# A change to a kernel

A Trainium2 kernel in raw Bass. Each change is traced through the code before it is run; then its result is given, and at the end why.

## The inputs

From the reference program:

~~~python
D_MODEL = 1024
BATCH = 1
SEQ = 512
DEPTH = 2
GRID_W = 64
Q_BLOCK = 128
N_BRANCHES = 4
BRANCH_WIDTH = 256
A_Q_HEADS = 4
A_KV_HEADS = 2
A_HEAD_DIM = 64
ROPE_THETA = 10000.0
SSM_HEADS = 4
SSM_HEAD_DIM = 64
SSM_GROUPS = 2
SSM_STATE = 128
SSM_CONV = 5
SSM_CHUNK = 128
DIFF_HEADS = 4
DIFF_QK_DIM = 32
DIFF_V_DIM = 64
REL_BUCKETS = 32
REL_MAX_DIST = 128
SGU_GROUPS = 4
SGU_GROUP_DIM = 64
SGU_CHUNK = 128
N_EXPERTS = 16
EC_CAPACITY = 2
D_FF_EXPERT = 1024
PLE_DIM = 256
EPS = 1e-6
IN_SIZES = (
    A_Q_HEADS * A_HEAD_DIM, A_KV_HEADS * A_HEAD_DIM, A_KV_HEADS * A_HEAD_DIM,
    SSM_HEADS * SSM_HEAD_DIM, SSM_HEADS * SSM_HEAD_DIM,
    SSM_GROUPS * SSM_STATE, SSM_GROUPS * SSM_STATE, SSM_HEADS, SSM_HEADS,
    DIFF_HEADS * 2 * DIFF_QK_DIM, DIFF_HEADS * 2 * DIFF_QK_DIM, DIFF_HEADS * DIFF_V_DIM,
    2 * SGU_GROUPS * SGU_GROUP_DIM,
)
IN_WIDTH = sum(IN_SIZES)
CONV_CH = SSM_HEADS * SSM_HEAD_DIM + 2 * SSM_GROUPS * SSM_STATE
HEAD_DIM = 64
BLOCK = 128
def setup_inputs(seed=0):
    out = dict(first_inputs(seed))
    for name, value in second_inputs(seed + 1).items():
        if name != "x":
            out[name + "_2"] = value
    return out
def setup_inputs(seed=0):
    import zlib
    import numpy as np
    out = dict(_drawn_inputs(seed))
    spreads = {}
    factors = {'g_qnorm': 8.0,
     'g_knorm': 8.0,
     'd_skip': 3.976,
     'g_sgu': 2.807,
     'b_spatial': 2.767,
     'g_ple': 4.825,
     'norm_g_2': 8.0,
     'b_ada_2': 6.608,
     'sinks_2': 64.0,
     'w_br_a_2': 2.898,
     'w_br_b_2': 2.775}
    for name, (base, spread) in spreads.items():
        noise = np.random.default_rng([zlib.crc32(name.encode()), seed]).standard_normal(out[name].shape)
        drawn = base * np.exp(spread * noise) if base else spread * noise
        out[name] = __import__('jax').numpy.asarray(drawn.astype(out[name].dtype))
    for name, factor in factors.items():
        out[name] = (out[name] * factor).astype(out[name].dtype)
    return out
~~~

## The kernel

This version passes the check below. Parts that the changes do not touch are left out, as marked.

~~~python
from contextlib import ExitStack
import math
import numpy as np
import concourse.bass as bass
from concourse import mybir
F32 = mybir.dt.float32
F32R = mybir.dt.float32r
ACT = mybir.ActivationFunctionType
ALU = mybir.AluOpType
AX_X = mybir.AxisListType.X
P = 128
S = 512
NT = S // P
D = 1024
KD = D // P
DEPTH = 2
# ... lines 17 to 20 left out
Z_Z, Z_XBC, Z_DT = 512, 768, 1536
C_Q, C_K, C_V = 1544, 1800, 2056
D_UV = 2312
# ... lines 24 to 29 stand in the diff
    "squares_ready", "var_ready", "root_ready", "rstd_ready", "scaled_by_vector", "scaled_by_scalar",
    "turned", "turned_taken_scalar", "turned_taken_vector",
    "weights_free", "product_ready", "product_taken_scalar", "product_taken_vector", "side_ready",
    "gate_ready", "gate_used", "merged_ready",
    "q_turned", "k_turned", "q_taken", "k_taken", "logits_ready", "logits_taken", "max_ready", "exp_done",
    "probs_ready", "probs_turned", "probs_turned_taken", "output_ready", "output_taken",
    "hi_ready", "lo_ready", "landed_0", "landed_1", "side_landed",
# ... lines 37 to 55 left out
    def add(self, name):
        self.name = name
        self.value = self.counts[name] = self.counts.get(name, 0) + 1
        return 1
def mixer_kernel(nc, a, out):
    with ExitStack() as ctx:
# ... lines 62 to 68 stand in the diff
        T_lo = ctx.enter_context(nc.sbuf_tensor("normed_T_lo", [P, KD, S], F32R))
        spare = nc.alloc_sbuf_tensor_at("spare_weights", [P, 8192], F32, offset=pair_at)
        ring_at = (nc.sbuf_base + 31) // 32 * 32
        W = sb("weight_ring", [P, 12288])
        landing = W[:, 0:4096].rearrange("p (b n) -> p b n", b=2)
        W_hi = nc.alloc_sbuf_tensor_at("weights_hi", [P, 2, 2048], F32R, offset=ring_at + 4 * 4096)
# ... lines 75 to 79 left out
        Zr = sb("projected", [P, NT * IN1])
# ... lines 81 to 86 left out
        R = sb("branches", [P, 7680])
        work_at = (nc.sbuf_base + 31) // 32 * 32
        T = sb("work", [P, 6144])
# ... lines 90 to 93 left out
        small = sb("small", [P, 640])
        PS = ctx.enter_context(nc.psum_tensor("ps", [P, 8, 512], F32))
        ident, ones = consts[:, 0:P], consts[:, P:2 * P]
        tri_le, tri_ge = consts[:, 2 * P:3 * P], consts[:, 3 * P:4 * P]
        neg_lt, neg_ge = consts[:, 4 * P:5 * P], consts[:, 5 * P:6 * P]
        neg_lt_ge = consts[:, 4 * P:6 * P]
        neg_le = consts[:, 6 * P:7 * P]
        iota = consts[:, 7 * P:7 * P + 64]
# ... lines 102 to 109 stand in the diff
        bias_tiles = R[:, 4096:4096 + 4 * 896].rearrange("p (h c) -> p h c", h=4)
        skew = nc.dram_tensor("skew_scratch", (4, P * 1025), F32, kind="Internal").ap()
# ... lines 112 to 118 stand in the diff
            s = signals.stage()
            onehot, rel = T[0:32, 0:1024], small[0:32, 0:4]
            rows = T[0:4, 2048:3072].rearrange("p (b n) -> p b n", b=2)
            with nc.Block() as block:
                @block.sync
                def _(e):
                    e.dma_start(rel, a["rel_bias"]).then_inc(s["inputs_loaded"], 16)
# ... lines 126 to 161 left out
        def turn_to_float32(e, s, n, scale_col=None, bias_col=None):
            for j in range(n):
# ... lines 164 to 166 left out
                dst, src = turned[:, j % 4, :], PS[:, j % 4, :]
# ... lines 168 to 181 left out
                e.scalar_tensor_tensor(T_lo[:, j, :], PS[:, j % 4, :], scale_col[:, j:j + 1], T_hi[:, j, :].bitcast(F32), ALU.mult, ALU.subtract).then_inc(s["lo_ready"], 1)
        def split_turned(e, s, n):
            for j in range(n):
                e.wait_ge(s["turned_taken_scalar"], j + 1)
                e.tensor_copy(T_hi[:, j, :], turned[:, j % 4, :]).then_inc(s["hi_ready"], 1)
                e.wait_ge(s["hi_ready"], j + 1)
                e.tensor_tensor(T_lo[:, j, :], turned[:, j % 4, :], T_hi[:, j, :].bitcast(F32), ALU.subtract).then_inc(s["lo_ready"], 1)
        def exact_products(e, dst, t, slot, kh, width, halves=2):
            w_hi = W_hi[:, slot, 0:4 * width].rearrange("p (k n) -> p k n", k=4)
            w_lo = W_lo[:, slot, 0:4 * width].rearrange("p (k n) -> p k n", k=4)
            for k in range(4):
                for m, (x, w) in enumerate(((T_hi, w_hi), (T_hi, w_lo), (T_lo, w_hi))):
# ... lines 194 to 200 stand in the diff
            with nc.Block() as block:
# ... lines 202 to 227 stand in the diff
                @block.scalar
                def _(e):
                    st = Tally()
                    e.activation(root, ident[:, 0:4], ACT.Sqrt).then_inc(s["scalar_step"], st.add("scalar_step"))
# ... lines 232 to 235 left out
                    e.activation(junk[:, 0:1], ssq[:, 0:1], ACT.Copy).then_inc(s["squares_ready"], 1)
                    e.wait_ge(s["var_ready"], 1)
                    e.activation(root, var, ACT.Sqrt).then_inc(s["root_ready"], 1)
                    e.wait_ge(s["rstd_ready"], 1)
                    for t in range(2, NT):
# ... lines 241 to 253 stand in the diff
                @block.vector
                def _(e):
                    st = Tally()
                    for t in range(2, NT):
                        if t > 2:
                            e.wait_ge(s[st.name], st.value)
                        e.tensor_tensor_reduce(squares, X[:, t, :], X[:, t, :], 1.0, 0.0, ALU.mult, ALU.add, ssq[:, t:t + 1]).then_inc(s["vector_step"], st.add("vector_step"))
# ... lines 261 to 272 left out
                    if ple is not None:
                        e.wait_ge(s["slab_hi"], 1)
                        e.tensor_tensor(W_lo[:, 0, :], landing[:, 0, :], W_hi[:, 0, :].bitcast(F32), ALU.subtract).then_inc(s["slab_lo"], 1)
                    if slabs is not None:
                        e.wait_ge(s["slab_hi"], 1)
                        e.tensor_tensor(ring_lo[:, 0, :], ring_land[:, 0, :], ring_hi[:, 0, :].bitcast(F32), ALU.subtract).then_inc(s["slab_lo"], 1)
# ... lines 279 to 285 stand in the diff
                    e.wait_ge(s["scaled_by_scalar"], 2)
                    e.wait_ge(s["scaled_by_vector"], 2)
                    turn_tensor(e, s, [[U[:, t, k * P:(k + 1) * P] for t in range(NT)] for k in range(KD)], by_scalar=True, free="lo_ready" if bias_col is None else "turned_taken_scalar")
        def split_hi(e, s, kh, width):
            n = 4 * width
            e.activation(W_hi[:, kh, 0:n], landing[:, kh, 0:n], ACT.Copy).then_inc(s["hi_ready"], 1)
        def split_lo(e, s, kh, width):
            n = 4 * width
            e.tensor_tensor(W_lo[:, kh, 0:n], landing[:, kh, 0:n], W_hi[:, kh, 0:n].bitcast(F32), ALU.subtract).then_inc(s["lo_ready"], 1)
        def land(e, s, kh, src, width):
            e.dma_start(landing[:, kh, 0:4 * width].rearrange("p (k n) -> p k n", k=4), src.rearrange("(k p) n -> p k n", p=P)).then_inc(s[f"landed_{kh}"], 16)
        def project_stage(w_dram, col0, chunks, width, total=None):
            s = signals.stage()
            total = total or chunks * width
            Z = z_view(total)
            pairs = chunks // 2
            last = total - width
            def columns_of(i, b, final):
                return slice(last, total) if final else bass.ds(i * (2 * width) + b * width, width)
            with nc.Block() as block:
                @block.sync
                def _(e):
                    signals.zero_other(e)
                    def load(i, b, final=False):
                        for kh in range(2):
                            e.wait_ge(s["lo_ready"], i * 4 + (2 * b + kh + 1))
                            cols = slice(col0 + last, col0 + total) if final else bass.ds(i * (2 * width) + (col0 + b * width), width)
                            land(e, s, kh, w_dram[kh * 512:(kh + 1) * 512, cols], width)
                    with e.Fori(0, pairs - 1) as i:
                        load(i, 0)
# ... lines 316 to 321 stand in the diff
                    def chunk(i, b):
                        for kh in range(2):
                            e.wait_ge(s["lo_ready"], i * 4 + (2 * b + kh + 3))
                            for t in range(NT):
                                if kh == 0:
                                    e.wait_ge(s["product_taken_vector" if t % 2 else "product_taken_scalar"], i * 4 + (2 * b + t // 2 + 1))
                                exact_products(e, PS[:, 4 * b + t, 0:width], t, kh, kh, width).then_inc(s["product_ready"], 1)
# ... lines 329 to 333 left out
                def take(e, i, b, odd, final=False):
                    for t in range(odd, NT, 2):
                        e.wait_ge(s["product_ready"], i * 16 + (8 * b + t + 13))
                        dst, src = Z[:, t, columns_of(i, b, final)], PS[:, 4 * b + t, 0:width]
# ... lines 338 to 364 left out
                    e.sem_inc(s["lo_ready"], 2)
# ... lines 366 to 397 left out
        def conv_stage(l):
            s = signals.stage()
            Z = z_view(IN1)
            cw = small[:, 0:30].rearrange("p (c k) -> p c k", c=6)
            cb = small[:, 32:38]
            sig = T[:, 0:3072].rearrange("p (c n) -> p c n", c=6)
# ... lines 404 to 440 left out
                        e.tensor_scalar(xc[:, c, :], x_pad[:, c, 0:512], cw[:, c, 0:1], cb[:, c:c + 1], ALU.mult, ALU.add).then_inc(s["vector_step"], st.add("vector_step"))
# ... lines 442 to 454 left out
        def decay_stage(l):
            s = signals.stage()
            Z = z_view(IN1)
# ... lines 458 to 461 left out
            spread = W[:, 0:4096].rearrange("p (d t h n) -> p d t h n", d=2, t=NT, h=4)
            pairs = [(d, t) for d in range(2) for t in range(NT)]
            with nc.Block() as block:
# ... lines 465 to 504 left out
                        e.tensor_tensor(v, v, delta[:, t, 4 * d:4 * d + 4].unsqueeze(2).to_broadcast([P, 4, P]), ALU.mult).then_inc(s["pool_ready"], 1)
                @block.vector
                def _(e):
                    st = Tally()
                    e.wait_ge(s["inputs_loaded"], 64)
                    e.tensor_tensor(dtx, Z[:, :, Z_DT:Z_DT + 8], dtb.unsqueeze(1).to_broadcast([P, NT, 8]), ALU.add).then_inc(s["stage_a"], st.add("stage_a"))
                    e.wait_ge(s[st.name], st.value)
                    e.wait_ge(s["stage_b"], 1)
                    e.scalar_tensor_tensor(delta, dtx, 0.0, sp, ALU.max, ALU.add).then_inc(s["vector_step"], st.add("vector_step"))
                    e.wait_ge(s[st.name], st.value)
                    e.scalar_tensor_tensor(dta, delta, -1.0, ea.unsqueeze(1).to_broadcast([P, NT, 8]), ALU.mult, ALU.mult).then_inc(s["stage_c"], st.add("stage_c"))
# ... lines 516 to 521 left out
                        e.tensor_copy(acs[:, d, :, :], PS[:, d, 0:16].rearrange("p (t h) -> p t h", t=NT)).then_inc(s["vector_step"], st.add("vector_step"))
                    e.wait_ge(s[st.name], st.value)
                    for i, (d, t) in enumerate(pairs):
                        e.wait_ge(s["stage_g"], i + 1)
                        rows = PS[:, 2 + i % 4, :].rearrange("p (h n) -> p h n", h=4)
                        last = 0 if d else P - 1
                        e.tensor_copy(r_last[:, d, t, :], rows[:, :, last]).then_inc(s["vector_step"], st.add("vector_step"))
# ... lines 529 to 537 left out
                        e.tensor_tensor(to_end[:, d, :, :], to_end[:, d, :, :], delta[:, :, 4 * d:4 * d + 4], ALU.mult).then_inc(s["vector_step"], st.add("vector_step"))
                    e.wait_ge(s[st.name], st.value)
        def scan_stage(l):
            s = signals.stage()
            Z = z_view(IN1)
# ... lines 543 to 545 left out
            sig = T[:, 1024:2048].rearrange("p (t n) -> p t n", t=NT)
# ... lines 547 to 556 left out
            with nc.Block() as block:
# ... lines 558 to 594 left out
                        e.tensor_tensor(h4(Y[:, t, :]), h4(tok[:, t, 0:256]), spread_h(dskip), ALU.mult).then_inc(s["pool_ready"], 1)
# ... lines 596 to 607 left out
                def _(e):
                    st = Tally()
                    for t in range(NT):
                        both = decay[:, 0, t, :, :]
                        e.tensor_tensor(both, both, decay[:, 1, t, :, :], ALU.add).then_inc(s["vector_step"], st.add("vector_step"))
                        for d in range(2):
                            e.tensor_tensor(h4(xw[:, d, t, :]), h4(tok[:, t, 0:256]), spread_h(to_end[:, d, t, :]), ALU.mult).then_inc(s["vector_step"], st.add("vector_step"))
                        e.wait_ge(s["stage_a"], t + 1)
                        e.wait_ge(s[st.name], st.value)
                        for g in range(2):
                            part = decay[:, 0, t, 2 * g:2 * g + 2, :]
# ... lines 619 to 623 left out
                        e.tensor_copy(prev[:, d, order[1], :], PS[:, 4 + order[0], d * 256:(d + 1) * 256]).then_inc(s["vector_step"], st.add("vector_step"))
# ... lines 625 to 627 left out
                            e.tensor_tensor(h4(tmp), h4(prev[:, d, now, :]), spread_h(r_last[:, d, now, :]), ALU.mult).then_inc(s["vector_step"], st.add("vector_step"))
                            e.wait_ge(s[st.name], st.value)
                            e.tensor_tensor(prev[:, d, nxt, :], tmp, PS[:, 4 + now, d * 256:(d + 1) * 256], ALU.add).then_inc(s["vector_step"], st.add("vector_step"))
                        e.wait_ge(s[st.name], st.value)
                    e.sem_inc(s["stage_d"], 1)
# ... lines 633 to 636 left out
                        e.tensor_tensor(y, y, PS[:, 2 + t // 2, (t % 2) * 256:(t % 2) * 256 + 256], ALU.add).then_inc(s["vector_step"], st.add("vector_step"))
# ... lines 638 to 642 left out
                            e.tensor_tensor(h4(off[:, t, :]), h4(PS[:, 4 + t, d * 256:(d + 1) * 256]), spread_h(acs[:, d, t, :]), ALU.mult).then_inc(s["vector_step"], st.add("vector_step"))
                            e.wait_ge(s[st.name], st.value)
                            e.tensor_tensor(y, y, off[:, t, :], ALU.add).then_inc(s["vector_step"], st.add("vector_step"))
                        e.wait_ge(s[st.name], st.value)
                        e.tensor_tensor(y, y, Z[:, t, Z_Z:Z_Z + 256], ALU.mult).then_inc(s["vector_step"], st.add("vector_step"))
                        e.wait_ge(s[st.name], st.value)
                        e.tensor_tensor(y, y, sig[:, t, :], ALU.mult).then_inc(s["stage_f"], st.add("stage_f"))
# ... lines 650 to 656 left out
                        e.scalar_tensor_tensor(Z[:, t, Z_XBC:Z_XBC + 256], Y[:, t, :], rstd[:, t:t + 1], gain, ALU.mult, ALU.mult).then_inc(s["vector_step"], st.add("vector_step"))
                    e.wait_ge(s[st.name], st.value)
        def embedding_stage(l):
# ... lines 660 to 662 left out
            with nc.Block() as block:
# ... lines 664 to 673 left out
                def _(e):
                    for q in range(2):
                        for kh in range(2):
# ... lines 677 to 682 left out
                            if q and kh == 0:
                                e.wait_ge(s["side_landed"], 16)
                                for t in range(NT):
# ... lines 686 to 688 left out
                                    ins.then_inc(s["side_ready"], 1)
                @block.scalar
                def _(e):
                    def sigmoids(q):
                        for t in range(NT):
                            e.wait_ge(s["product_ready"], 8 * q + 4 + t + 1)
# ... lines 695 to 700 stand in the diff
                    split_hi(e, s, 0, 512)
                    sigmoids(0)
                    e.wait_ge(s["landed_1"], 16)
# ... lines 704 to 706 left out
                def _(e):
# ... lines 708 to 711 left out
                    def add(q):
                        for t in range(NT):
                            d = X[:, t, q * 512:(q + 1) * 512]
                            e.wait_ge(s["exp_done"], NT * q + t + 1)
                            if q:
                                e.wait_ge(s["side_ready"], t + 1)
                            e.tensor_tensor(tmp[:, t, :], sg[:, t, :], PS[:, 4 + t, :], ALU.mult).then_inc(s["gate_used"], st.add("gate_used"))
                            e.wait_ge(s[st.name], st.value)
                            e.tensor_tensor(d, d, tmp[:, t, :], ALU.add).then_inc(s["vector_step"], st.add("vector_step"))
                    split(1, 1)
                    split(2, 0)
                    add(0)
# ... lines 724 to 743 stand in the diff
            mx, sm, inv = (small[:, 4 * i:4 * i + 4] for i in range(3))
            def bc(ap):
                return ap.unsqueeze(2).to_broadcast([P, NT, N_EXP])
            with nc.Block() as block:
# ... lines 748 to 758 stand in the diff
                    e.wait_ge(s["lo_ready"], 1)
                    for k in range(KD):
                        for m, (x, w) in enumerate(((T_hi, router_hi), (T_hi, router_lo), (T_lo, router_hi))):
                            ins = e.matmul(PS[0:N_EXP, 3, :], w[:, k, :], x[:, k, :], start=k == 0 and m == 0, stop=k == KD - 1 and m == 2)
                    ins.then_inc(s["product_ready"], 1)
# ... lines 764 to 774 left out
                    ins.then_inc(s["stage_g"], 1)
                @block.scalar
                def _(e):
                    e.wait_ge(s["product_ready"], 1)
                    e.activation(scores_T, PS[0:N_EXP, 3, :], ACT.Copy).then_inc(s["product_taken_scalar"], 1)
                    e.wait_ge(s["max_ready"], 1)
# ... lines 781 to 798 stand in the diff
                    e.wait_ge(s["stage_a"], 1)
                    scores = PS[:, 0, 0:NT * N_EXP].rearrange("p (t n) -> p t n", t=NT)
                    e.tensor_reduce(mx, scores, AX_X, ALU.max).then_inc(s["vector_step"], st.add("vector_step"))
                    e.wait_ge(s[st.name], st.value)
                    e.tensor_tensor(aff, scores, bc(mx), ALU.subtract).then_inc(s["max_ready"], 1)
                    e.wait_ge(s["exp_done"], 1)
                    e.tensor_reduce(sm, aff, AX_X, ALU.add).then_inc(s["vector_step"], st.add("vector_step"))
# ... lines 806 to 808 left out
                    e.tensor_tensor(aff, aff, bc(inv), ALU.mult).then_inc(s["stage_c"], st.add("stage_c"))
                    e.wait_ge(s["stage_e"], 1)
                    e.tensor_copy(left, aff_T).then_inc(s["vector_step"], st.add("vector_step"))
# ... lines 812 to 817 left out
                    e.tensor_scalar(mask, left, 0.0, None, ALU.is_lt).then_inc(s["vector_step"], st.add("vector_step"))
                    e.wait_ge(s[st.name], st.value)
                    e.wait_ge(s["pool_ready"], 1)
                    e.tensor_tensor_scan(rank, ones_row, mask, 0.0, ALU.mult, ALU.add).then_inc(s["vector_step"], st.add("vector_step"))
                    e.wait_ge(s[st.name], st.value)
                    e.tensor_tensor(rank, rank, mask, ALU.mult).then_inc(s["vector_step"], st.add("vector_step"))
                    e.wait_ge(s[st.name], st.value)
                    e.tensor_scalar(rank, rank, -1.0, None, ALU.add).then_inc(s["stage_f"], st.add("stage_f"))
# ... lines 826 to 931 stand in the diff
        def modulation_stage(l):
            s = signals.stage()
            cs = T[:, 0:8]
            g_col = T[:, 8:16]
            b_rows = T[:, 1024:2048].rearrange("p (b n) -> p b n", b=2)
            rows = T[:, 2048:3072].rearrange("p (b n) -> p b n", b=2)
            slot_loaded = [s["stage_a"], s["stage_b"], s["stage_c"], s["stage_d"]]
# ... lines 939 to 983 left out
                    e.tensor_tensor(cs, cs, c_col, ALU.mult).then_inc(s["stage_e"], 1)
# ... lines 985 to 988 left out
                        e.tensor_tensor(rows[row, b, :], PS[row, b, :], b_rows[row, b, :], ALU.add).then_inc(s["stage_f"], 1)
                    e.wait_ge(s["product_ready"], 1)
                    e.tensor_copy(shift_col.rearrange("p (b q) -> p b q", b=2), PS[:, 2:4, 0:4]).then_inc(s["vector_step"], st.add("vector_step"))
                    e.scalar_tensor_tensor(scale_col2.rearrange("p (b q) -> p b q", b=2), PS[:, 4:6, 0:4], 1.0, g_col.rearrange("p (b q) -> p b q", b=2), ALU.add, ALU.mult).then_inc(s["vector_step"], st.add("vector_step"))
                    e.wait_ge(s[st.name], st.value)
        def layer2_stage(l):
# ... lines 995 to 1015 left out
            side_landed = [s["side_landed_0"], s["side_landed_1"]]
# ... lines 1017 to 1112 left out
            spent, part = 0, 0
# ... lines 1114 to 1151 left out
            slabs = len(slab_cols)
# ... lines 1153 to 1502 left out
                                e.tensor_copy(st["dst"], PS[0:st["rows"], b, :]).then_inc(s["dense_vector"], 1)
                            else:
                                e.tensor_scalar(st["dst"], PS[0:st["rows"], b, :], st["scale"], None, ALU.mult).then_inc(s["dense_vector"], 1)
                        elif kind == "tok":
                            e.tensor_copy(st["dst"], PS[:, b, 0:256]).then_inc(s["dense_vector"], 1)
                        elif kind == "silu":
                            e.wait_ge(s["dense_scalar"], st["sigmoid"])
                            e.scalar_tensor_tensor(st["dst"], th[:, st["n"] % 2, :], 1.0, bank, ALU.add, ALU.mult).then_inc(s["dense_vector"], 1)
# ... lines 1511 to 1661 left out
        def late_stage(l):
            s = signals.stage()
            Z = z_view(IN1)
# ... lines 1665 to 1780 left out
            with nc.Block() as block:
# ... lines 1782 to 2013 left out
                def _(e):
                    st_ = Tally()
                    evicted, last = set(), -1
# ... lines 2017 to 2143 left out
                    for what, n in order:
                        if what == "dense":
                            dense(n)
                            last = n
# ... lines 2148 to 2255 left out
        gain_col = small[:, 136:144]
        all_keys = lambda t: (0, NT)
        def columns(name, l):
            return a[name][l, :, :]
# ... lines 2260 to 2272 stand in the diff
            embedding_stage(l)
            if signals.bank != first_bank:
                clear_stage()
        row_norm_stage("g_final", False)
        first_bank = signals.bank
        with nc.Fori(0, DEPTH) as l:
# ... lines 2279 to 2284 left out
def shape_constants():
# ... lines 2286 to 2292 left out
    mats = np.concatenate([np.eye(P), np.ones((P, P)), le, le.T, neg(lt), neg(le.T), neg(le), np.tile(np.arange(64), (P, 1)), (i % 64)[:, None], swap, twice, twice_swap, -le.T.astype(np.float32), -np.ones((P, P))], 1).astype(np.float32)
# ... lines 2294 to 2316 left out
def kernel(**inputs):
# ... lines 2318 to 2323 left out
    columns = lambda v: v.reshape(v.shape[0], -1, P).transpose(0, 2, 1)
# ... lines 2325 to 2340 left out
    slabs = lambda v: v.reshape(DEPTH, KD, P, -1, 256).transpose(0, 3, 2, 1, 4).reshape(DEPTH, -1, P, KD * 256)
# ... lines 2342 to 2368 left out
~~~

## The check

Each version is built for the chip and then run in the instruction-level simulator with its race detector on. The run must end, and the outputs must be finite and agree with the reference within bounds. A version can fail by a data race, a semaphore race, a deadlock, NaN or inf, wrong values, a read of memory that it has not written, or a refusal by the build. The simulator fills memory that was never written with NaN and refuses most reads of bytes that still belong to an earlier tile.

## Change 1, to the kernel above

~~~diff
--- before.py
+++ after.py
@@ -24,6 +24,7 @@
 IN1 = 2824
 A2, B2, C2, M2 = 0, 2372, 3652, 5700
 N_EXP, CAP, FF = 16, 64, 1024
+EXPERT_LOADS = 32 * 12 * (N_EXP // 2) // 8
 MAXH = 8
 SIGNALS = [
     "inputs_loaded", "stored", "vector_step", "scalar_step",
@@ -62,7 +63,7 @@
         def sb(name, shape):
             return ctx.enter_context(nc.sbuf_tensor(name, shape, F32))
         signals = Signals(nc, ctx)
-        slot_loaded = [ctx.enter_context(nc.semaphore(f"expert_slot_loaded_{n}")) for n in range(6)]
+        slot_loaded = [ctx.enter_context(nc.semaphore(f"expert_slot_loaded_{n}")) for n in range(8)]
         X = sb("residual", [P, NT, D])
         pair_at = (nc.sbuf_base + 31) // 32 * 32
         T_hi = ctx.enter_context(nc.sbuf_tensor("normed_T_hi", [P, KD, S], F32R))
@@ -102,8 +103,8 @@
         slot_of = consts[:, 7 * P + 64:7 * P + 65]
         swap, twice, twice_swap, minus_tri, minus_ones = (consts[:, (7 + i) * P + 65:(8 + i) * P + 65] for i in range(5))
         cos_T, sin_T = rope_T[:, 0, :], rope_T[:, 1, :]
-        p_T = Zr[:, 4096:5120].rearrange("p (k n) -> p k n", k=2)
-        ple_side = T[:, 4096:5120].rearrange("p (k n) -> p k n", k=2)
+        p_T = T[:, 4096:5120].rearrange("p (k n) -> p k n", k=2)
+        ple_side = T[:, 5120:6144].rearrange("p (k n) -> p k n", k=2)
         def ple_side_w(l, c):
             return a["w_ple"][l, :, c * 512:(c + 1) * 512].rearrange("(k p) n -> p k n", p=P)
         U = Zr[:, 0:NT * D].rearrange("p (t d) -> p t d", t=NT)
@@ -112,7 +113,6 @@
         bias_rows = nc.dram_tensor("bias_scratch", (4, 1024), F32, kind="Internal").ap()
         x_saved = nc.dram_tensor("residual_scratch", (S, D), F32, kind="Internal").ap()
         gate_saved = nc.dram_tensor("gate_scratch", (1, D), F32, kind="Internal").ap()
-        route = nc.dram_tensor("route_scratch", (2, N_EXP, S), F32, kind="Internal").ap()
         def z_view(width):
             return Zr[:, 0:NT * width].rearrange("p (t d) -> p t d", t=NT)
         def load_constants():
@@ -194,7 +194,7 @@
                     ins = e.matmul(dst, x[:, 4 * kh + k, t * P:(t + 1) * P], w[:, k, :],
                                    start=kh == 0 and k == 0 and m == 0, stop=kh == halves - 1 and k == 3 and m == 2)
             return ins
-        def norm_stage(loads, scale_col, bias_col=None, before_experts=False, save=False, slabs=None, spread_bias=False, ple=None):
+        def norm_stage(loads, scale_col, bias_col=None, experts_of=None, save=False, slabs=None, ple=None):
             s = signals.stage()
             junk, squares = T[:, 0:D], T[:, 3072:3072 + D]
             ssq, var, root, rstd = (small[:, 4 * i:4 * i + 4] for i in range(4))
@@ -202,26 +202,18 @@
                 @block.sync
                 def _(e):
                     signals.zero_other(e)
-                    if ple is not None:
-                        e.dma_start(p_T, a["p"][ple, :, :, :]).then_inc(s["side_landed"], 16)
-                        e.dma_start(ple_side[:, :, :], ple_side_w(ple, 0)).then_inc(s["side_landed"], 16)
-                        for kh in range(2):
-                            land(e, s, kh, a["w_ple_gate"][ple, kh * 512:(kh + 1) * 512, 0:512], 512)
-                    if before_experts or slabs is not None:
+                    if experts_of is not None or slabs is not None:
                         e.sem_clear(range(slot_loaded[0].num, slot_loaded[-1].num + 1))
                     if slabs is not None:
                         for q in range(3):
                             e.dma_start(ring_land[:, q, :], slabs(q)).then_inc(slot_loaded[q] if q else s["slab_landed_0"], 16)
                     for dst, src in loads:
                         e.dma_start(dst, src).then_inc(s["inputs_loaded"], 16)
+                    if experts_of is not None:
+                        for v in range(6):
+                            load_expert_weights(e, experts_of, 0, v)
                     if loads:
                         e.wait_ge(s["inputs_loaded"], 16 * len(loads))
-                    if spread_bias:
-                        for h in range(4):
-                            e.dma_start(skew[h:h + 1, :].rearrange("a (p c) -> (a p) c", p=P)[:, 0:1024], bias_rows[h, :].partition_broadcast(P)).then_inc(s["side_landed"], 16)
-                        e.wait_ge(s["side_landed"], 64)
-                    if ple is not None:
-                        e.wait_ge(s["landed_1"], 16)
                     if save:
                         e.dma_start(x_saved.rearrange("(t p) d -> p t d", p=P), X[:, :, :]).then_inc(s["stored"], 16)
                         e.wait_ge(s["stored"], 16)
@@ -241,13 +233,13 @@
                         e.activation(U[:, t, :], X[:, t, :], ACT.Copy, scale=rstd[:, t:t + 1]).then_inc(s["scaled_by_scalar"], 1)
                     if loads:
                         e.wait_ge(s["inputs_loaded"], 16 * len(loads))
+                    if ple is not None:
+                        e.wait_ge(slot_loaded[0], EXPERT_LOADS + 16)
+                        e.activation(W_hi[:, 0, :], landing[:, 0, :], ACT.Copy).then_inc(s["slab_hi"], 1)
                     if bias_col is None:
                         scaled_hi(e, s, KD, scale_col)
                     else:
                         turn_to_float32(e, s, KD, scale_col, bias_col)
-                    if ple is not None:
-                        e.wait_ge(s["landed_0"], 16)
-                        e.activation(W_hi[:, 0, :], landing[:, 0, :], ACT.Copy).then_inc(s["slab_hi"], 1)
                     if slabs is not None:
                         e.wait_ge(s["slab_landed_0"], 16)
                         e.activation(ring_hi[:, 0, :], ring_land[:, 0, :], ACT.Copy).then_inc(s["slab_hi"], 1)
@@ -279,7 +271,7 @@
                 @block.tensor
                 def _(e):
                     if ple is not None:
-                        e.wait_ge(s["side_landed"], 32)
+                        e.wait_ge(slot_loaded[2], EXPERT_LOADS + 32)
                         for t in range(NT):
                             for k in range(2):
                                 e.matmul(PS[:, 4 + t, :], p_T[:, k, t * P:(t + 1) * P], ple_side[:, k, :], start=k == 0, stop=k == 1)
@@ -316,6 +308,9 @@
                         load(i, 1)
                     load(pairs - 1, 0)
                     load(pairs - 1, 1, final=True)
+                    for h in range(4):
+                        e.dma_start(skew[h:h + 1, :].rearrange("a (p c) -> (a p) c", p=P)[:, 0:1024], bias_rows[h, :].partition_broadcast(P)).then_inc(s["side_landed"], 16)
+                    e.wait_ge(s["side_landed"], 64)
                 @block.tensor
                 def _(e):
                     e.sem_inc(s["product_ready"], 8)
@@ -695,6 +690,7 @@
                             if q:
                                 e.wait_ge(s["gate_used"], t + 1)
                             e.activation(sg[:, t, :], PS[:, t, :], ACT.Sigmoid).then_inc(s["exp_done"], 1)
+                    e.wait_ge(slot_loaded[1], EXPERT_LOADS + 16)
                     split_hi(e, s, 1, 512)
                     e.wait_ge(s["landed_0"], 16)
                     e.wait_ge(s["product_ready"], 4)
@@ -724,20 +720,29 @@
                     split(3, 1)
                     add(1)
                     e.wait_ge(s[st.name], st.value)
-        chosen = Zr[:, 4096:8192].rearrange("p (t n) -> p t n", t=NT)
-        halves = [W[:, 2048 * n:2048 * (n + 1)] for n in range(6)] + [T[:, 4096:6144], Zr[:, 9216:11264]] + [spare[:, 2048 * n:2048 * (n + 1)] for n in range(4)]
-        ring = [[halves[2 * n + ex].rearrange("p (k n) -> p k n", k=4) for ex in range(2)] for n in range(6)]
+        chosen = T[:, 3072:3584].rearrange("p (t n) -> p t n", t=NT)
+        affinity = small[:, 192:256].rearrange("p (t n) -> p t n", t=NT)
+        ranks_tok = small[:, 256:320].rearrange("p (t n) -> p t n", t=NT)
+        slot_weight = small[:, 320:321]
+        router_w = T[:, 4096:4224].rearrange("p (k n) -> p k n", k=KD)
+        halves = [W[:, 2048 * n:2048 * (n + 1)] for n in range(6)] + [R[:, 2048 * n:2048 * (n + 1)] for n in range(3)]
+        halves += [Zr[:, 2048 * n:2048 * (n + 1)] for n in range(2, 5)] + [spare[:, 2048 * n:2048 * (n + 1)] for n in range(4)]
+        ring = [[halves[2 * n + ex].rearrange("p (k n) -> p k n", k=4) for ex in range(2)] for n in range(8)]
+        spread = nc.alloc_sbuf_tensor_at("spread", [P, S], F32R, offset=work_at + 4 * 3584)
+        result_lo = nc.alloc_sbuf_tensor_at("result_lo", [P, 2, 512], F32R, offset=work_at)
+        result_hi = nc.alloc_sbuf_tensor_at("result_hi", [P, 2, 512], F32R, offset=work_at + 4 * 1024)
         mats = ["w_exp_gate", "w_exp_up", "w_exp_down"]
-        def load_expert_weights(e, l, i, v):
-            mat, half, kh = v // 4, (v // 2) % 2, v % 2
+        def load_expert_weights(e, l, i2, u):
+            mat, half, kh = u % 12 // 4, u // 2 % 2, u % 2
             for ex in range(2):
-                src = a[mats[mat]][l, bass.ds(i * 2 + ex, 1), half, kh, :, :].rearrange("a p n -> p (a n)")
-                e.dma_start(halves[2 * (v % 6) + ex], src).then_inc(slot_loaded[v % 6], 16)
+                src = a[mats[mat]][l, bass.ds(i2 * 4 + (2 * (u // 12) + ex), 1), half, kh, :, :].rearrange("a p n -> p (a n)")
+                e.dma_start(halves[2 * (u % 8) + ex], src).then_inc(slot_loaded[u % 8], 16)
+        def choose(e, i):
+            return e.tensor_tensor(chosen.rearrange("p t (x c) -> p t x c", x=2), iota.unsqueeze(1).unsqueeze(1).to_broadcast([P, NT, 2, CAP]),
+                                   ranks_tok[:, :, bass.ds(i * 2, 2)].unsqueeze(3).to_broadcast([P, NT, 2, CAP]), ALU.is_equal)
         def route_stage(l):
             s = signals.stage()
-            wr = T[:, 0:128].rearrange("p (k n) -> p k n", k=KD)
-            aff = T[:, 128:192].rearrange("p (t n) -> p t n", t=NT)
-            ranks_tok = T[:, 192:256].rearrange("p (t n) -> p t n", t=NT)
+            wr, aff = router_w, affinity
             aff_T, left, mask, ones_row, rank = (T[0:N_EXP, 512 * i + 512:512 * i + 1024] for i in range(5))
             top = T[0:N_EXP, 256:264]
             scores_T = T[0:N_EXP, 3072:3584]
@@ -748,11 +753,8 @@
                 @block.sync
                 def _(e):
                     signals.zero_other(e)
-                    e.dma_start(wr, a["w_router"][l, :, :].rearrange("(k p) n -> p k n", p=P)).then_inc(s["inputs_loaded"], 16)
-                    for v in range(4):
-                        load_expert_weights(e, l, 0, v)
-                    e.wait_ge(s["stage_a"], 1)
-                    for v in range(4, 6):
+                    e.wait_ge(s["product_ready"], 1)
+                    for v in range(6, 8):
                         load_expert_weights(e, l, 0, v)
                 @block.tensor
                 def _(e):
@@ -781,18 +783,12 @@
                     e.activation(aff, aff, ACT.Exp).then_inc(s["exp_done"], 1)
                     e.wait_ge(s["stage_d"], 1)
                     e.activation(aff_T, PS[0:N_EXP, 1, :], ACT.Copy).then_inc(s["stage_e"], 1)
-                    e.wait_ge(s["stage_e"], 1)
-                    e.dma_start(route[1, :, :], aff_T).then_inc(s["stored"], 16)
-                    e.wait_ge(s["stage_f"], 1)
-                    e.dma_start(route[0, :, :], rank).then_inc(s["stored"], 16)
-                    e.wait_ge(s["stored"], 32)
                 @block.gpsimd
                 def _(e):
                     e.memset(ones_row, 1.0).then_inc(s["pool_ready"], 1)
                 @block.vector
                 def _(e):
                     st = Tally()
-                    e.wait_ge(s["inputs_loaded"], 16)
                     e.tensor_copy(router_hi[:, :, :], wr).then_inc(s["hi_ready"], 1)
                     e.wait_ge(s["hi_ready"], 1)
                     e.tensor_tensor(router_lo[:, :, :], wr, router_hi[:, :, :].bitcast(F32), ALU.subtract).then_inc(s["lo_ready"], 1)
@@ -826,106 +822,139 @@
                     e.wait_ge(s["stage_g"], 1)
                     e.tensor_copy(ranks_tok, PS[:, 2, 0:NT * N_EXP].rearrange("p (t n) -> p t n", t=NT)).then_inc(s["vector_step"], st.add("vector_step"))
                     e.wait_ge(s[st.name], st.value)
-                    for t in range(NT):
-                        e.tensor_tensor(chosen[:, t, :].rearrange("p (x c) -> p x c", x=N_EXP), iota.unsqueeze(1).to_broadcast([P, N_EXP, CAP]),
-                                           ranks_tok[:, t, :].unsqueeze(2).to_broadcast([P, N_EXP, CAP]), ALU.is_equal).then_inc(s["vector_step"], st.add("vector_step"))
+                    choose(e, 0).then_inc(s["vector_step"], st.add("vector_step"))
                     e.wait_ge(s[st.name], st.value)
         def expert_stage(l, gain_col):
             s = signals.stage()
-            xe = Zr[:, 8192:9216].rearrange("p (k n) -> p k n", k=KD)
-            who = R[:, 0:512]
-            weight = R[:, 512:1024]
-            spread = R[:, 1024:1536]
-            sig, hid, hid_T, ye = (T[:, 1024 * i:1024 * i + 1024] for i in range(4))
+            xe = Zr[:, 10240:11264].rearrange("p (k n) -> p k n", k=KD)
+            sig, hid, hid_T = (T[:, 1024 * i:1024 * i + 1024] for i in range(3))
             hid_Tv = hid_T.rearrange("p (k n) -> p k n", k=KD)
+            sig2, hid2 = (v.rearrange("p (b n) -> p b n", b=2) for v in (sig, hid))
+            n_pairs = N_EXP // 2
             with nc.Block() as block:
                 @block.sync
                 def _(e):
                     signals.zero_other(e)
-                    for v in range(6, 12):
-                        e.wait_ge(s["weights_free"], v - 5)
-                        load_expert_weights(e, l, 0, v)
-                    with e.Fori(1, N_EXP // 2) as i:
-                        for v in range(12):
-                            e.wait_ge(s["weights_free"], i * 12 + (v - 5))
-                            load_expert_weights(e, l, i, v)
+                    for u in range(8, 24):
+                        e.wait_ge(s["weights_free"], u - 7)
+                        load_expert_weights(e, l, 0, u)
+                    with e.Fori(1, n_pairs // 2) as i2:
+                        for u in range(24):
+                            e.wait_ge(s["weights_free"], i2 * 24 + (u - 7))
+                            load_expert_weights(e, l, i2, u)
+                    e.dma_start(p_T, a["p"][l, :, :, :]).then_inc(slot_loaded[2], 16)
+                    e.dma_start(ple_side[:, :, :], ple_side_w(l, 0)).then_inc(slot_loaded[2], 16)
+                    e.wait_ge(s["weights_free"], 12 * n_pairs - 7)
+                    for kh in range(2):
+                        e.dma_start(landing[:, kh, :].rearrange("p (k n) -> p k n", k=4), a["w_ple_gate"][l, kh * 512:(kh + 1) * 512, 0:512].rearrange("(k p) n -> p k n", p=P)).then_inc(slot_loaded[kh], 16)
                 @block.tensor
                 def _(e):
-                    e.sem_inc(s["stage_h"], 8)
-                    with e.Fori(0, N_EXP // 2) as i:
+                    def gather(i):
+                        e.wait_ge(s["stage_f"], i)
+                        e.wait_ge(s["stage_g"], i)
                         for k in range(KD):
                             for t in range(NT):
                                 ins = e.matmul(PS[:, 6 + k // 4, (k % 4) * P:(k % 4 + 1) * P], U[:, t, k * P:(k + 1) * P],
-                                               chosen[:, t, bass.ds(i * P, P)], start=t == 0, stop=t == NT - 1)
+                                               chosen[:, t, :], start=t == 0, stop=t == NT - 1)
                             if k % 4 == 3:
                                 ins.then_inc(s["stage_a"], 1)
+                    def pair(i2, par, last):
+                        i = i2 * 2 + par
+                        for t in range(NT):
+                            e.transpose(PS[:, 4, t * P:(t + 1) * P], chosen[:, t, :], ident)
+                        for t in range(NT):
+                            ins = e.matmul(PS[:, 5, 0:2], chosen[:, t, :], affinity[:, t, bass.ds(i * 2, 2)], start=t == 0, stop=t == NT - 1)
+                        ins.then_inc(s["rotated"], 1)
                         e.wait_ge(s["stage_b"], i * 2 + 2)
-                        e.wait_ge(s["stage_h"], i * 8 + 8)
                         def products(v):
                             mat, half, kh = v // 4, (v // 2) % 2, v % 2
-                            e.wait_ge(slot_loaded[v % 6], i * 64 + 32 * (v // 6 + 1))
+                            u = 12 * par + v
+                            e.wait_ge(slot_loaded[u % 8], i2 * 96 + 32 * (u // 8 + 1))
                             lhs = hid_Tv if mat == 2 else xe
                             for k in range(4):
                                 for ex in range(2):
-                                    ins = e.matmul(PS[64 * ex:64 * ex + 64, 2 * mat + half, :], lhs[:, 4 * kh + k, 64 * ex:64 * ex + 64], ring[v % 6][ex][:, k, :],
+                                    ins = e.matmul(PS[64 * ex:64 * ex + 64, 2 * mat + half, :], lhs[:, 4 * kh + k, 64 * ex:64 * ex + 64], ring[u % 8][ex][:, k, :],
                                                    start=kh == 0 and k == 0, stop=kh == 1 and k == 3)
                             ins.then_inc(s["weights_free"], 1)
                         for v in range(8):
+                            if v % 2 == 0:
+                                e.wait_ge(s["stage_h"], i * 8 + (5 + v // 2))
                             products(v)
                         e.wait_ge(s["stage_d"], i + 1)
                         for k in range(KD):
                             ins = e.transpose(PS[:, 6 + k // 4, (k % 4) * P:(k % 4 + 1) * P], hid[:, k * P:(k + 1) * P], ident)
                             if k % 4 == 3:
                                 ins.then_inc(s["stage_e"], 1)
+                        e.wait_ge(s["pool_ready"], i + 1)
+                        e.wait_ge(s["output_ready"], i + 1)
                         e.wait_ge(s["stage_f"], i + 1)
                         e.wait_ge(s["stage_g"], i + 1)
                         for v in range(8, 12):
                             products(v)
-                        e.wait_ge(s["output_taken"], i + 1)
-                        e.wait_ge(s["output_ready"], i + 1)
+                        if not last:
+                            e.wait_ge(s["hi_ready"], i + 1)
+                            gather(i + 1)
+                        e.wait_ge(s["lo_ready"], i + 1)
                         for q in range(8):
                             t, half = q // 2, q % 2
                             if q >= 4:
                                 e.wait_ge(s["stage_h"], i * 8 + (q + 5))
-                            e.matmul(PS[:, q % 4, :], spread[:, t * P:(t + 1) * P], ye[:, half * 512:(half + 1) * 512], start=True, stop=True).then_inc(s["side_ready"], 1)
+                            for part in (result_hi, result_lo):
+                                ins = e.matmul(PS[:, q % 4, :], spread[:, t * P:(t + 1) * P], part[:, half, :], start=part is result_hi, stop=part is result_lo)
+                            ins.then_inc(s["side_ready"], 1)
+                    e.sem_inc(s["stage_h"], 8)
+                    gather(0)
+                    with e.Fori(0, n_pairs // 2 - 1) as i2:
+                        pair(i2, 0, False)
+                        pair(i2, 1, False)
+                    pair(n_pairs // 2 - 1, 0, False)
+                    pair(n_pairs // 2 - 1, 1, True)
                 @block.scalar
                 def _(e):
-                    e.sem_inc(s["pool_ready"], 1)
-                    with e.Fori(0, N_EXP // 2) as i:
-                        e.wait_ge(s["pool_ready"], i + 1)
-                        for ex in range(2):
-                            for dst, which in ((who, 0), (weight, 1)):
-                                src = route[which, bass.ds(i * 2 + ex, 1), :].to_broadcast([64, S])
-                                e.dma_start(dst[ex * 64:(ex + 1) * 64, :], src).then_inc(s["inputs_loaded"], 16)
+                    with e.Fori(0, n_pairs) as i:
+                        e.wait_ge(s["rotated"], i + 1)
+                        e.activation(spread[:, :], PS[:, 4, :], ACT.Copy).then_inc(s["output_ready"], 1)
                         e.wait_ge(s["weights_free"], i * 12 + 4)
-                        e.activation(sig.rearrange("p (b n) -> p b n", b=2), PS[:, 0:2, :], ACT.Sigmoid).then_inc(s["stage_c"], 1)
+                        e.activation(sig2, PS[:, 0:2, :], ACT.Sigmoid).then_inc(s["stage_c"], 1)
                         e.wait_ge(s["stage_e"], i * 2 + 1)
                         e.activation(hid_T[:, 0:512], PS[:, 6, :], ACT.Copy).then_inc(s["stage_f"], 1)
                         e.wait_ge(s["weights_free"], i * 12 + 12)
-                        e.activation(ye.rearrange("p (b n) -> p b n", b=2), PS[:, 4:6, :], ACT.Copy).then_inc(s["output_taken"], 1)
+                        e.wait_ge(s["pool_ready"], i + 1)
+                        e.activation(result_hi[:, :, :], PS[:, 4:6, :], ACT.Copy, scale=slot_weight).then_inc(s["output_taken"], 1)
                 @block.vector
                 def _(e):
-                    with e.Fori(0, N_EXP // 2) as i:
+                    def take_gathered(i):
                         for b in range(2):
                             e.wait_ge(s["stage_a"], i * 2 + (b + 1))
                             e.tensor_tensor(xe[:, 4 * b:4 * b + 4, :], PS[:, 6 + b, :].rearrange("p (k n) -> p k n", k=4),
                                             gain_col[:, 4 * b:4 * b + 4].unsqueeze(2).to_broadcast([P, 4, P]), ALU.mult).then_inc(s["stage_b"], 1)
-                        e.wait_ge(s["inputs_loaded"], i * 64 + 64)
-                        e.scalar_tensor_tensor(spread, who, slot_of, weight, ALU.is_equal, ALU.mult).then_inc(s["output_ready"], 1)
+                    def pair(i, last):
+                        e.wait_ge(s["rotated"], i + 1)
+                        for ex in range(2):
+                            ins = e.tensor_copy(slot_weight[64 * ex:64 * ex + 64, :], PS[64 * ex:64 * ex + 64, 5, ex:ex + 1])
+                        ins.then_inc(s["pool_ready"], 1)
+                        if not last:
+                            choose(e, i + 1).then_inc(s["hi_ready"], 1)
                         e.wait_ge(s["stage_c"], i + 1)
-                        e.tensor_tensor(hid.rearrange("p (b n) -> p b n", b=2), sig.rearrange("p (b n) -> p b n", b=2), PS[:, 0:2, :], ALU.mult).then_inc(s["vector_step"], 1)
+                        e.tensor_tensor(hid2, sig2, PS[:, 0:2, :], ALU.mult).then_inc(s["vector_step"], 1)
                         e.wait_ge(s["weights_free"], i * 12 + 8)
                         e.wait_ge(s["vector_step"], i + 1)
-                        e.tensor_tensor(hid.rearrange("p (b n) -> p b n", b=2), hid.rearrange("p (b n) -> p b n", b=2), PS[:, 2:4, :], ALU.mult).then_inc(s["stage_d"], 1)
+                        e.tensor_tensor(hid2, hid2, PS[:, 2:4, :], ALU.mult).then_inc(s["stage_d"], 1)
                         e.wait_ge(s["stage_e"], i * 2 + 2)
                         e.tensor_copy(hid_T[:, 512:1024], PS[:, 7, :]).then_inc(s["stage_g"], 1)
-                        e.wait_ge(s["output_ready"], i + 1)
-                        e.tensor_copy(small[:, 0:1], spread[:, 0:1]).then_inc(s["pool_ready"], 1)
+                        e.wait_ge(s["output_taken"], i + 1)
+                        e.scalar_tensor_tensor(result_lo[:, :, :], PS[:, 4:6, :], slot_weight, result_hi[:, :, :].bitcast(F32), ALU.mult, ALU.subtract).then_inc(s["lo_ready"], 1)
+                        if not last:
+                            take_gathered(i + 1)
                         for q in range(8):
                             t, half = q // 2, q % 2
                             d = X[:, t, half * 512:(half + 1) * 512]
                             e.wait_ge(s["side_ready"], i * 8 + (q + 1))
                             e.tensor_tensor(d, d, PS[:, q % 4, :], ALU.add).then_inc(s["stage_h"], 1)
+                    take_gathered(0)
+                    with e.Fori(0, n_pairs - 1) as i:
+                        pair(i, False)
+                    pair(n_pairs - 1, True)
         shift_col, scale_col2, c_col = small[:, 136:144], small[:, 144:152], small[:, 152:160]
         sink_row = small[:, 176:184]
         BRT2 = R[:, 0:6144].rearrange("p (k n) -> p k n", k=12)
@@ -2260,13 +2289,13 @@
         load_constants()
         first_bank = signals.bank
         with nc.Fori(0, DEPTH) as l:
-            norm_stage([(gain_col, columns("g_mix", l))], gain_col, save=True, spread_bias=True)
+            norm_stage([(gain_col, columns("g_mix", l))], gain_col, save=True)
             project_stage(a["w_in"][l, :, :], 0, 6, 472, IN1)
             conv_stage(l)
             decay_stage(l)
             scan_stage(l)
             late_stage(l)
-            norm_stage([(gain_col, columns("g_moe", l))], gain_col, before_experts=True)
+            norm_stage([(gain_col, columns("g_moe", l)), (router_w, a["w_router"][l, :, :].rearrange("(k p) n -> p k n", p=P))], gain_col, experts_of=l)
             route_stage(l)
             expert_stage(l, gain_col)
             norm_stage([(gain_col, columns("g_ple", l))], gain_col, ple=l)
~~~

### Trace

1. The diff in order.
- `EXPERT_LOADS` is added: 32·12·8//8 = 384. `slot_loaded` grows from 6 to 8 semaphores.
- `p_T` becomes T[4096:5120] and `ple_side` becomes T[5120:6144]. The `route` DRAM scratch goes.
- `norm_stage` drops its PLE loads, the skew spread and the `landed_1` wait. It gains weight loads v = 0..5. Its PLE waits become `slot_loaded[0]` and `slot_loaded[2]`.
- `project_stage` spreads skew on sync, with `side_landed`.
- The embedding waits on `slot_loaded[1]`.
- The weight ring has 8 slots over W, R, Zr and spare. `chosen` holds one pair. `affinity`, `ranks_tok` and `slot_weight` lie in `small`; `spread`, `result_lo` and `result_hi` are F32R views of T.
- `route_stage` loads v = 6, 7 after `product_ready` and makes the first `chosen`.
- `expert_stage` is rebuilt over banks 0-7, with PLE loads at its end.
- The last calls pass `router_w` and `experts_of=l`.

2. Ring memory. Slots 0-2 are W[0:12288], slot 3 is R[0:4096], slot 4 is R[4096:6144] plus Zr[4096:6144], slot 5 is Zr[6144:10240], and slots 6-7 are spare. U ends at Zr 4096, and `xe` is Zr[10240:11264] of 11296. Spare lies over T_hi and T_lo, which the router products read. Loads 6 and 7 sit behind `e.wait_ge(s["product_ready"], 1)`, which closes that overlap. The places of `router_hi` and `turned` are left out.

3. `router_w` is T[4096:4224], while the norm uses T[0:4096]. The removed `inputs_loaded` wait in route is replaced by `e.wait_ge(s["inputs_loaded"], 16 * len(loads))` with two loads, on sync, before the block ends. The read has its data.

4. Ring reuse. Load u of trip i2 waits `weights_free` >= 24·i2 + u - 7, which means product 24·i2 + u - 8, the previous user of the slot, is done. At i2 = 0, u = 8 the wait is 1; at i2 = 3, u = 23 it is 88. Products wait i2·96 + 32·(u//8 + 1): u = 0 gives 32, and u = 16 at i2 = 3 gives 384. Each slot is loaded 12 times for 384, matching `EXPERT_LOADS`.

5. T overlays in a pair. `result_lo` covers `sig`, and `result_hi` covers `hid`. `hid` was last read by the transposes before products 8-11, and ACT writes `result_hi` after `weights_free` >= 12i+12. The next `sig` write waits for product 3 of the next pair. PE matmuls complete in program order, as the Trainium skill's TensorE page states, so the previous scatters have read `result_lo` by then. Nothing is overwritten early.

6. Banks 4 and 5. Transposes fill bank 4, affinity matmuls bank 5, then `rotated` fires. ACT copies bank 4 and DVE copies bank 5. Down products write both after `pool_ready` and `output_ready` reach i+1. ACT reads both for `result_hi`; DVE reads them only after `output_taken`. The next transposes follow scatters that waited on `lo_ready`. The reads never meet.

7. Banks 0-3. `stage_h` starts at 8. At i = 1, v = 0 waits 13, so pair 0's add q = 4 on bank 0 is done; v = 6 waits 16, so all are done. At i = 0, q = 4 waits 9, one add. Banks 6-7: `gather(i+1)` follows `stage_f` and `stage_g` at i+1. These counts fit.

8. `chosen`: `choose(e, i + 1)` follows `rotated` >= i+1, after gather, transposes and affinity matmuls have read it; `gather(i+1)` waits `hi_ready` >= i+1. The last pair skips both. The operand has three free dimensions, fitting a 3-D pattern.

9. Does `slot_weight` reach ACT whole, since only its second copy increments? DVE is strict FIFO, and the second copy starts in another quadrant, so by the held model it starts after the first finishes. DVE's own later read is behind `output_taken`, which ACT raises after `pool_ready`. Ordered.

10. Are the PLE loads at the end safe in memory? `p_T` and `ple_side` use T[4096:6144], which the expert stage leaves alone. `landing` is W[0:4096], exactly slot 0. Its last user is u = 16 of trip 3, product 72+16 = 88, done at count 89. The wait is 12·8 - 7 = 89. Memory is protected.

11. Do these loads disturb the semaphores they share? Slot 2 is last loaded at u = 18, i2 = 3, issued at `weights_free` >= 83; PE waits `slot_loaded[2]` >= 288+96 = 384 before product 90. Sync leaves the loop after `weights_free` >= 88 for u = 23, then issues at once `e.dma_start(p_T, ...).then_inc(slot_loaded[2], 16)` and the `ple_side` load, +16 more. At count 88 only products 0..87 are known done, so PE may not yet have passed the wait for product 90.

12. Can 384 be reached otherwise? Before u = 18's load the semaphore is 352. Its two DMAs bring 32, and the PLE DMAs another 32, all possibly in flight together. The PLE pair alone makes 384. Sync never waits for the u = 18 load, and no `weights_free` >= 91 wait precedes the PLE loads.

13. Does queue order close it? Both are on sync. The Trainium skill's DMA page says completion is not FIFO per issuing engine, and warns that two DMAs in flight on one semaphore can satisfy a wait before the earlier data has landed. So product 90 may read slot 2 early; the wait can be met by the wrong increments.

14. Slot 1 has the same shape. u = 17 is product 89, with a wait of 384. The kh = 1 landing load increments `slot_loaded[1]` after count 89, which proves only product 88 done. Slot 0 is clean: u = 16 has been consumed.

15. The totals are sound afterwards: 400 for slots 0 and 1 and 416 for slot 2 require every increment. The `sem_clear` stands before the next layer's loads in a later block. The skew spread is awaited at 64 in project; its readers are left out.

16. Weighing. The dataflow inside a pair holds, and no certain deadlock or wrong index was found. The fault is `slot_loaded[2]`, and `slot_loaded[1]` with it: PLE increments land while the last expert wait on that semaphore may still be pending. It exists in the first layer's expert stage. In-order simulated DMA could leave values right, but a detector of semaphore ordering should report it. The forecast is a semaphore race; the doubt is whether the detector takes same-queue DMAs as ordered.

Verdict before the run: it fails with a semaphore race (chance of passing: 30 in 100).

### Result

The version failed with a semaphore race.

~~~text
SemaphoreRace: PE (I-6398) waits for semaphore $249 expert_slot_loaded_1 >= 384, which can be met by SP (I-5565) (incremented it to 368), SP (I-5566) (incremented it to 384) and also by SP (I-5566) (incremented it to 384), SP (I-5619) (incremented it to 400): on hardware the wait may pass after either.
~~~

## Trying a fix

Step 14 found this: PE's wait for `expert_slot_loaded_1` >= 384, before product 89, races SP's increment to 400 by I-5619, the kh = 1 landing load. Step 11's slot 2 has the same slip. Slot 1 needs count 90; slot 2 needs 91.

~~~diff
--- before.py
+++ after.py
@@ -843,9 +843,10 @@
                             e.wait_ge(s["weights_free"], i2 * 24 + (u - 7))
                             load_expert_weights(e, l, i2, u)
+                    for kh in range(2):
+                        e.wait_ge(s["weights_free"], 12 * n_pairs - 7 + kh)
+                        e.dma_start(landing[:, kh, :].rearrange("p (k n) -> p k n", k=4), a["w_ple_gate"][l, kh * 512:(kh + 1) * 512, 0:512].rearrange("(k p) n -> p k n", p=P)).then_inc(slot_loaded[kh], 16)
+                    e.wait_ge(s["weights_free"], 12 * n_pairs - 5)
                     e.dma_start(p_T, a["p"][l, :, :, :]).then_inc(slot_loaded[2], 16)
                     e.dma_start(ple_side[:, :, :], ple_side_w(l, 0)).then_inc(slot_loaded[2], 16)
-                    e.wait_ge(s["weights_free"], 12 * n_pairs - 7)
-                    for kh in range(2):
-                        e.dma_start(landing[:, kh, :].rearrange("p (k n) -> p k n", k=4), a["w_ple_gate"][l, kh * 512:(kh + 1) * 512, 0:512].rearrange("(k p) n -> p k n", p=P)).then_inc(slot_loaded[kh], 16)
                 @block.tensor
                 def _(e):
~~~

Counts 89, 90 and 91 prove that PE has passed the last expert waits on slots 0, 1 and 2, so each later increment is ordered after its wait. PE reaches 96 without any of these loads, so no deadlock arises, and the totals stay 400, 400 and 416. The remaining risk is a fault hidden behind the first: the embedding's left-out buffers may overlap the moved `ple_side`, and the later stages have not been shown to run. Chance of passing: 83 in 100.

The patched version passed the check.

The run confirms that the patch clears the reported race, and the check found no later fault behind it; the patched version was not run on a chip. It cures the fault with exact counts, one for each slot. The `slot_loaded[2]` order had no message of its own, and no run tested it alone. It gives up the early start of the `p_T` and `ple_side` loads, which left at count 88 and now wait for 91.

## Why change 1 failed

The Trainium skill's DMA page gives the rule: completion is not FIFO per issuing engine, and DMAs in flight on one semaphore can fill an earlier wait's count. In the kernel before the change, the PLE loads used `side_landed` and `landed_0`/`landed_1` in a later block, never the slot semaphores. By that page a chip could be harmed: product 89 could read weights that have not landed. That was not run on a chip.

The trace in hindsight. Steps 11 to 14 decided it, with step 13 supplying the rule, and these hold. The result settles the doubt in step 16: the detector does not take these same-queue DMAs as ordered. For `slot_loaded[2]` the case rests on the arithmetic of steps 11 and 12; the message does not name it, and the patched version closes it with the wait for 91. Steps 2 and 15 touched left-out lines and said so.

To carry over. When a prefetch reuses a ring slot's semaphore, check, slot by slot, that its increment is ordered either after the consumer's last wait on that same semaphore or after the increments which that wait counts; protecting the buffer bytes of one slot, or issuing from the same queue, does not order the increments.
